# A change to a kernel

A Trainium2 kernel in raw Bass. Each change is traced through the code before it is run; then its result is given, and at the end why.

## The inputs

From the reference program:

~~~python
D_MODEL = 1024
BATCH = 1
SEQ = 128
DEPTH = 2
DEC_BATCH = 1
DEC_SEQ = 128
PAST_LEN = 128
GRID_W = 64
N_MIXERS = 2
EPS = 1e-6
D_RNN = 1280
LRU_BLOCKS = 16
LRU_BLOCK = D_RNN // LRU_BLOCKS
CONV_W = 4
CONV_LEFT = 2
LRU_C = 8.0
N_HEADS = 8
HEAD_DIM = 64
V_DIM = 2 * HEAD_DIM
QK_W = N_HEADS * 2 * HEAD_DIM
ROPE_PAIRS = HEAD_DIM // 4
ROPE_THETA = 10000.0
Q_BLOCK = 128
N_EXPERTS = 64
N_GROUPS = 8
TOPK_GROUPS = 4
TOP_K = 8
D_EXPERT = 256
D_SHARED = 256
ROUTED_SCALE = 2.5
kernel_name = 'hybrid_rglru_diffattn_moe_diffusion_step'
_drawn_inputs = setup_inputs
def setup_inputs(seed: int = 0) -> dict:
    key = jax.random.key(seed)
    ks = jax.random.split(key, 32)
    n_lru = (DEPTH + N_MIXERS - 1) // N_MIXERS
    n_attn = DEPTH // N_MIXERS
    D = D_MODEL
    def nrm(k, shape, scale):
        return jax.random.normal(k, shape, jnp.float32) * scale
    u = jax.random.uniform(ks[15], (n_lru, 2, D_RNN), jnp.float32, 0.9, 0.999)
    return {
        'x_prompt': nrm(ks[0], (BATCH, SEQ, D), 1.0),
        'x_sample': nrm(ks[1], (DEC_BATCH, DEC_SEQ, D), 1.0),
        'c': nrm(ks[2], (DEC_BATCH, D), 1.0),
        'state_lru': nrm(ks[3], (DEC_BATCH, n_lru, 2, D_RNN), 0.5),
        'cache_k': nrm(ks[4], (DEC_BATCH, n_attn, PAST_LEN, N_HEADS, 2 * HEAD_DIM), 1.0),
        'cache_v': nrm(ks[5], (DEC_BATCH, n_attn, PAST_LEN, N_HEADS, V_DIM), 1.0),
        'c_ctx': nrm(ks[6], (D,), 1.0),
        'mod_w': nrm(ks[7], (DEPTH, D, 6 * D), 0.5 * D ** -0.5),
        'mod_b': nrm(ks[8], (DEPTH, 6 * D), 0.02),
        'norm_g': 1.0 + nrm(ks[9], (DEPTH, 4, D), 0.05),
        'lru_w_in': nrm(ks[10], (n_lru, D, 2 * D_RNN), D ** -0.5),
        'lru_conv_w': nrm(ks[11], (n_lru, CONV_W, D_RNN), CONV_W ** -0.5),
        'lru_conv_b': nrm(ks[12], (n_lru, D_RNN), 0.02),
        'lru_gate_w': nrm(ks[13], (n_lru, 2, 2, LRU_BLOCKS, LRU_BLOCK, LRU_BLOCK), LRU_BLOCK ** -0.5),
        'lru_gate_b': nrm(ks[14], (n_lru, 2, 2, D_RNN), 0.1),
        'lru_lambda': jnp.log(u) - jnp.log1p(-u),
        'lru_w_out': nrm(ks[16], (n_lru, D_RNN, D), D_RNN ** -0.5),
        'attn_w_qkv': nrm(ks[17], (n_attn, D, 3 * QK_W), D ** -0.5),
        'attn_lambda': nrm(ks[18], (n_attn, 4, HEAD_DIM), 0.1),
        'attn_subln': 1.0 + nrm(ks[19], (n_attn, V_DIM), 0.05),
        'attn_w_o': nrm(ks[20], (n_attn, N_HEADS * V_DIM, D), (N_HEADS * V_DIM) ** -0.5),
        'moe_router': nrm(ks[21], (DEPTH, D, N_EXPERTS), D ** -0.5),
        'moe_router_bias': nrm(ks[22], (DEPTH, N_EXPERTS), 0.01),
        'moe_w_gate': nrm(ks[23], (DEPTH, N_EXPERTS, D, D_EXPERT), D ** -0.5),
        'moe_w_up': nrm(ks[24], (DEPTH, N_EXPERTS, D, D_EXPERT), D ** -0.5),
        'moe_w_down': nrm(ks[25], (DEPTH, N_EXPERTS, D_EXPERT, D), D_EXPERT ** -0.5),
        'shared_w_gate': nrm(ks[26], (DEPTH, D, D_SHARED), D ** -0.5),
        'shared_w_up': nrm(ks[27], (DEPTH, D, D_SHARED), D ** -0.5),
        'shared_w_down': nrm(ks[28], (DEPTH, D_SHARED, D), D_SHARED ** -0.5),
    }
def setup_inputs(seed=0):
    import zlib
    import numpy as np
    out = dict(_drawn_inputs(seed))
    spreads = {}
    factors = {}
    for name, (base, spread) in spreads.items():
        noise = np.random.default_rng([zlib.crc32(name.encode()), seed]).standard_normal(out[name].shape)
        drawn = base * np.exp(spread * noise) if base else spread * noise
        out[name] = __import__('jax').numpy.asarray(drawn.astype(out[name].dtype))
    for name, factor in factors.items():
        out[name] = (out[name] * factor).astype(out[name].dtype)
    return out
~~~

## The kernel

This version passes the check below. Parts that the changes do not touch are left out, as marked.

~~~python
import math
from collections import namedtuple
from contextlib import ExitStack
import numpy as np
import concourse.bass as bass
from concourse import mybir
F32 = mybir.dt.float32
I32 = mybir.dt.int32
U32 = mybir.dt.uint32
BF16 = mybir.dt.bfloat16
ALU = mybir.AluOpType
ACT = mybir.ActivationFunctionType
AX = mybir.AxisListType.X
P = 128
NS = 2
T = NS * P
D = 1024
KD = D // P
R = 1280
KR = R // P
BLK = 80
HALF = 640
H = 8
HD = 64
E = 64
NG = 8
TOPG = 4
# ... lines 28 to 35 stand in the diff
LAM0 = 0.8 - 0.6 * math.exp(-0.3)
SCALE = HD ** -0.5
RING = 4
SLOT = 6144
# ... lines 40 to 45 left out
N_EXPERT = (36, 112)
# ... lines 47 to 49 left out
G_START = [0, 0, 128, 256, 384]
G_END = [256, 384, 512, 640, 640]
G_OFF = [0, 256, 640, 1024, 1408]
G_HALF = 1664
GATE_BANKS = (0, 1, 2, 3, 7)
XM_BANKS = (5, 6, 2, 3)
G_INPUTS = [[k for k in range(5) if G_START[k] <= c * P < G_END[k]] for c in range(5)]
# ... lines 57 to 63 stand in the diff
    c[:, C_TRI:C_TRI + P] = np.triu(np.ones((P, P)))
    c[:, C_ONE:C_ONE + P] = 1.0
    c[:, C_IOTA:C_IOTA + 64] = np.arange(64)
    c[:, C_E] = np.arange(P)
    c[:, C_EPS] = EPS
# ... lines 69 to 74 stand in the diff
    ar = (t // 64).astype(np.float32)[:, None] * freqs
    ac = (t % 64).astype(np.float32)[:, None] * freqs
# ... lines 77 to 79 left out
SEMAPHORES = """
# ... lines 81 to 86 left out
win_done gelu_ready xr_ready xc_ready gate_summed gates_ready tanh_exp_done q_ready m_ready
# ... lines 88 to 95 stand in the diff
""".split()
PAIR_SEMAPHORES = """
# ... lines 98 to 103 stand in the diff
        self.eng, self.sem, self.n = eng, sem, 0
    def keep(self, ins):
        ins.then_inc(self.sem, 1)
        self.n += 1
    def settle(self):
        self.eng.wait_ge(self.sem, self.n)
def slot_value(n):
    expert = [e for n0 in N_EXPERT for e in range(n0, n0 + E)]
    silent = N_LEFT_OUT + tuple(range(N_GATE, N_GATE + RING))
    return sum(0 if m in silent else 32 if m in expert else 48 for m in range(n % RING, n + 1, RING))
def trunk(nc, a, outs):
    y_prompt, y_sample, new_state, new_k, new_v = outs
    ctx = ExitStack()
    with ctx:
        def sb(name, shape, dt=F32):
            return ctx.enter_context(nc.sbuf_tensor(name, shape, dt))
        sem = {name: ctx.enter_context(nc.semaphore(name)) for name in SEMAPHORES}
        s = namedtuple("Signals", SEMAPHORES)(**sem)
        extra = [namedtuple("Extra", ["loaded"] + PAIR_SEMAPHORES)(
            *[sem[f"x{L}_{n}"] for n in ["loaded"] + PAIR_SEMAPHORES]) for L in (0, 1)]
        ring = sb("ring", [P, RING, SLOT])
        con = sb("con", [P, C_N])
# ... lines 126 to 141 left out
        PS = ctx.enter_context(nc.psum_tensor("PS", [P, 8, 512], F32))
        ident, tri, ones = con[:, C_ID:C_ID + P], con[:, C_TRI:C_TRI + P], con[:, C_ONE:C_ONE + P]
        iota, ecol, epsc = con[:, C_IOTA:C_IOTA + 64], con[:, C_E:C_E + 1], con[:, C_EPS:C_EPS + 1]
# ... lines 145 to 176 left out
        xg, hE, hT2 = c(KD, P), c(F), c(2, P)
        c(D // 2)
# ... lines 179 to 194 stand in the diff
        shared_w = c(SLOT)
        oparts = [shared_w[:, q * (D // 2):(q + 1) * (D // 2)].bitcast(BF16) for q in range(3)]
# ... lines 197 to 203 stand in the diff
        qT, kT = c(H, NS, P), c(H, 3, P)
# ... lines 205 to 238 left out
        for st, dst in ((0, 2), (None, 0), (1, 1)):
# ... lines 240 to 244 left out
        def slot(n):
            return ring[:, n % RING]
        def loaded(eng, n):
# ... lines 248 to 256 left out
        def mod_copied(eng, m):
            if m in MOD_DVE:
                eng.wait_ge(s.mod_dve, MOD_DVE.index(m) + 1)
            if m in MOD_ACT:
                eng.wait_ge(s.mod_act, MOD_ACT.index(m) + 1)
# ... lines 262 to 268 left out
        def bc(ap, axis, n):
            v = ap.unsqueeze(axis)
            shape = list(v.shape)
            shape[axis] = n
# ... lines 273 to 278 stand in the diff
                with eng.If(count > 2):
                    with eng.Fori(1, XITEMS // 2) as i:
# ... lines 281 to 287 left out
        block = ctx.enter_context(nc.Block())
        @block.sync
        def _(eng):
            def load_rows(n, src, k, width):
                v = ring_view(n, k, width)
                done = sem[f"slot{n % RING}_loaded"]
# ... lines 294 to 296 left out
                else:
                    cut = {8: (0, 3, 6, 8), 5: (0, 2, 4, 5)}[k]
# ... lines 299 to 301 left out
            def load_gate_up(place, gate, up, done):
                v = place[:, 0:4096].rearrange("p (m n) -> p m n", m=2)
                for i, w in enumerate((gate, up)):
                    eng.dma_start(v[:, i, :], w.rearrange("(p k) f -> p (k f)", p=P)).then_inc(done, 16)
            def load_down(place, down, done):
                eng.dma_start(place[:, 4096:6144], down.rearrange("(p c) n -> p (c n)", p=P)).then_inc(done, 16)
            def load_shared(gate, up, down, done):
                v = shared_w[:, 0:4096].rearrange("p (k m f) -> p k m f", k=KD, m=2)
                for i, w in enumerate((gate, up)):
                    eng.dma_start(v[:, :, i, :], w.rearrange("(k p) f -> p k f", p=P)).then_inc(done, 16)
                eng.dma_start(shared_w[:, 4096:6144].rearrange("p (c n) -> p c n", c=2),
                              down.rearrange("(c p) n -> p c n", p=P)).then_inc(done, 16)
            def slot_sem(n):
                return sem[f"slot{n % RING}_loaded"]
            def moe_loads(L, free_router, free_shared, free_first):
# ... lines 317 to 320 left out
                for e in (3, 1, 0, 2) if L == 0 else (3, 0, 1, 2):
# ... lines 322 to 346 stand in the diff
            def load_mod(m):
# ... lines 348 to 352 left out
            for n in range(1, N_GATE):
                if n > RING:
                    eng.wait_ge(*used(n - RING))
# ... lines 356 to 361 left out
            for j in range(4):
# ... lines 363 to 365 left out
                src = a["lru_gate_w"][0, d, g].rearrange("(h b) i j -> b i h j", h=2)
                for b in range(8):
                    r = b * BLK
                    while r < (b + 1) * BLK:
                        k = r // P
                        end = min((k + 1) * P, (b + 1) * BLK)
                        col = G_OFF[k] + b * BLK - G_START[k]
                        eng.dma_start(store[r - k * P:end - k * P, :, col:col + BLK],
                                      src[b, r - b * BLK:end - b * BLK]).then_inc(sem[f"gate{j}_loaded"], 16)
# ... lines 375 to 388 left out
            for j in (2, 3, 0, 1, 4, 5):
# ... lines 390 to 396 stand in the diff
                          [:, :, j * 512:(j + 1) * 512], KD, 512)
# ... lines 398 to 412 left out
        def _(eng):
# ... lines 414 to 435 left out
        def _(eng):
            def mm(out, lhsT, rhs, first, last):
                return eng.matmul(out, lhsT, rhs, start=first, stop=last, skip_group_check=True)
# ... lines 439 to 550 left out
            def gather(sg_, j, Sb):
                eng.wait_ge(sg_.s_ready, j + 1)
                for half in range(2):
                    for i in range(4):
                        k = half * 4 + i
                        for part in range(3):
                            for st in range(NS):
                                ins = mm(PS[:, 6 + half, i * P:(i + 1) * P],
                                         parts[part][:, st * D + k * P:st * D + (k + 1) * P], Sb[:, st, :],
                                         part + st == 0, part + st == 3)
                    ins.then_inc(sg_.gathered, 1)
# ... lines 562 to 574 stand in the diff
                for fc in range(2):
                    ins = eng.transpose(PS[:, 7, fc * P:(fc + 1) * P], hE[:, fc * P:(fc + 1) * P], ident)
# ... lines 577 to 601 stand in the diff
                        ins = mm(PS[:, 2 * st + half, :], wT[buf][:, st * P:(st + 1) * P],
# ... lines 603 to 612 stand in the diff
                w = ring_view(N_ROUTER[L], KD, E)
                for k in range(KD):
# ... lines 615 to 631 left out
                for fc in range(2):
# ... lines 633 to 637 left out
                    if fc == 0:
                        eng.wait_ge(s.router_copied, L + 1)
                        eng.wait_ge(s.xm_dve, 2 * L + 1)
                        eng.wait_ge(s.mask_ready, L + 1)
                        mm(PS[:, 4, 0:E], tri, mask[:, 0, :], True, True)
                        mm(PS[:, 4, E:2 * E], ones, mask[:, 0, :], True, False)
# ... lines 644 to 672 stand in the diff
                    for half in range(2):
                        for fc in range(2):
# ... lines 675 to 713 stand in the diff
                mm(PS[:, 7, 0:64], ident, ones[:, 0:64], True, True).then_inc(s.y_done, 1)
# ... lines 715 to 802 left out
        def _(eng):
# ... lines 804 to 901 left out
            def copy_gathered(sg_, j):
                eng.wait_ge(sg_.gathered, 2 * j + 1)
                eng.copy(xg[:, 0:4, :].rearrange("p k n -> p (k n)"), PS[:, 6, :]).then_inc(sg_.xg_act, 1)
# ... lines 905 to 910 left out
            def moe(L):
# ... lines 912 to 928 left out
                eng.copy(parts[1], x32).then_inc(s.xm_act, 1)
# ... lines 930 to 954 stand in the diff
                    copy_hidden(xs, i)
                    copy_down(xs, i)
# ... lines 957 to 1014 left out
        def _(eng):
# ... lines 1016 to 1149 left out
            for d in range(2):
                eng.wait_ge(s.ix_ready, d + 1)
                for c in range(KR):
# ... lines 1153 to 1156 left out
                    for st in range(NS):
                        cut = slice(st * P, (st + 1) * P)
# ... lines 1159 to 1163 left out
                    if d:
# ... lines 1165 to 1167 left out
                        eng.tensor_tensor(gel[:, c, :], gel[:, c, :], HF[:, c, :], ALU.mult).then_inc(s.yT_ready, 1)
# ... lines 1169 to 1177 left out
            for n in range(4):
                L, q = divmod(n, 2)
                dve.keep(eng.tensor_tensor(gg[:, n], modT[:, L, 24 * q + 16:24 * q + 24],
                                           bc(gvec(L, 2 * q + 1), 2, NS), ALU.mult))
            dve.settle()
# ... lines 1183 to 1213 stand in the diff
            def rest_of_down(sg_, j):
# ... lines 1215 to 1219 left out
            def lowest_of_down(sg_, j):
                eng.wait_ge(sg_.o_act, 3 * j + 3)
                eng.tensor_tensor(oparts[2], orest, oparts[1], ALU.subtract).then_inc(sg_.o_dve, 1)
# ... lines 1223 to 1271 left out
            def moe(L):
# ... lines 1273 to 1280 left out
                def shared_hidden(fc):
# ... lines 1282 to 1342 stand in the diff
                        rest_of_down(s, j)
# ... lines 1344 to 1357 stand in the diff
                    rest_of_down(xs, i)
# ... lines 1359 to 1362 left out
            def rope_in_place(w):
                src = qkv[:, w, 1].rearrange("p (h a b j) -> p h a b j", h=2 * H, a=2, b=2)
# ... lines 1365 to 1370 left out
                src = qkv[:, w, 1].rearrange("p (h d) -> p h d", h=2 * H)
                dve.keep(eng.tensor_tensor(src, src, bc(con[:, C_COS:C_COS + HD], 1, 2 * H), ALU.mult))
                dve.settle()
                eng.tensor_tensor(qkv[:, w, 1], qkv[:, w, 1], rope[:, w], ALU.add).then_inc(s.roped, 1)
# ... lines 1375 to 1460 left out
~~~

## The check

Each version is built for the chip and then run in the instruction-level simulator with its race detector on. The run must end, and the outputs must be finite and agree with the reference within bounds. A version can fail by a data race, a semaphore race, a deadlock, NaN or inf, wrong values, a read of memory that it has not written, or a refusal by the build. The simulator fills memory that was never written with NaN and refuses most reads of bytes that still belong to an earlier tile.

## Change 1, to the kernel above

~~~diff
--- before.py
+++ after.py
@@ -28,8 +28,29 @@
 F = 256
 SLOTS = 64
 XITEMS = T * 8 // SLOTS
-ITEMS = E + XITEMS
-PAIRS = E // 2
+STATIC = 4
+BODY = "BABABABD"
+ROUNDS = 3
+PASSES = 2 + ROUNDS * len(BODY)
+COLS = 4 * PASSES
+ITEMS = COLS + 2 * XITEMS
+SUBS = {"A": (0, 0, 1, 1), "B": (0, 0, 1, 2), "D": (0, 0, 0, 1)}
+FIRST = [sum(SUBS[q][-1] + 1 for q in BODY[:i]) for i in range(len(BODY))]
+PER_ROUND = sum(SUBS[q][-1] + 1 for q in BODY)
+def column_ranks():
+    big, mid = iter(range(STATIC, STATIC + ROUNDS)), iter(range(STATIC + ROUNDS, E))
+    lanes = [[(0, 2), (1, 2)], [(2, 2), (3, 2)]]
+    n_mid = ROUNDS * (BODY.count("B") + 2 * BODY.count("A"))
+    small = iter(range(STATIC + ROUNDS + n_mid, E))
+    for _ in range(ROUNDS):
+        for kind in BODY:
+            if kind == "A":
+                lanes.append([(next(mid), 2), (next(mid), 2)])
+            elif kind == "B":
+                lanes.append([(next(mid), 2), (next(small), 1), (next(small), 1)])
+            else:
+                lanes.append([(next(big), 3), (next(small), 1)])
+    return [(rank, block) for places in lanes for rank, blocks in places for block in range(blocks)]
 EPS = 1e-6
 ROUTED = 2.5
 BIG = 3.0e38
@@ -57,7 +78,11 @@
 C_ID, C_TRI, C_ONE, C_IOTA, C_E, C_EPS, C_COS, C_SIN = 0, 128, 256, 384, 448, 449, 450, 514
 C_SEL = 578
 C_FOLD = 580
-C_N = 644
+C_RANK = 644
+C_PLACE = C_RANK + COLS
+C_KEY = C_PLACE + COLS
+C_STEP = C_KEY + 1
+C_N = C_STEP + 4
 def constants():
     c = np.zeros((P, C_N), np.float32)
     c[:, C_ID:C_ID + P] = np.eye(P)
@@ -69,6 +94,11 @@
     c[:, C_FOLD:C_FOLD + E] = np.tile(np.eye(E), (2, 1))
     for stream in range(NS):
         c[stream::32, C_SEL + stream] = 1.0
+    for i, (rank, block) in enumerate(column_ranks()):
+        c[:, C_RANK + i], c[:, C_PLACE + i] = rank, -1.0 - 32 * block
+    c[:, C_KEY] = E - 1 - np.arange(P)
+    c[0:STATIC, C_KEY] = 1e5 * (STATIC - np.arange(STATIC))
+    c[:, C_STEP:C_STEP + 4] = SLOTS * np.arange(4)
     pairs = HD // 4
     freqs = (10000.0 ** (-np.arange(pairs, dtype=np.float32) / pairs)).astype(np.float32)
     t = np.arange(P)
@@ -88,8 +118,8 @@
 ix_ready u_ready exps_done decay_ready yT_ready wout_half mixer_done
 state_ready state_turned state_copied state_stored rms_out x_new
 logits_done scores_ready xm_turned xm_dve xm_act xm_pool sh_summed sh_silu sh_h router_summed router_copied
-mask_ready ranks_done pos_ready nb_ready hi_done m_cols_ready ppT_turned ppT_ready
-xtable_done xtable_ready
+mask_ready ranks_done pos_ready plan_dve plan_pe ids_ready ppT_turned ppT_ready
+xtable_ready
 lam_ready qkv_summed qkv_act qkv_dve roped qk_turned qkT_act qkT_dve
 sc_done nm_ready p_ready w_ready wt_turned wt_ready pv_done o_copied o_squared o_rms o_normed oT_turned
 oT_act oT_dve wo_done kv_stored outputs_stored y_done
@@ -98,6 +128,8 @@
 s_ready gathered xg_act xg_dve gu_done silu_ready h_ready h_turned hT_ready down_done
 o_act o_dve wT_turned wT_ready scattered
 """.split()
+PLAN_DVE = {"keys_ready": 1, "cols_ready": 2, "nb_ready": 3, "m_cols_ready": 4}
+PLAN_PE = {"keys_spread": 1, "ids_done": 2, "hi_done": 3, "table_done": 4, "extra_done": 5}
 SEMAPHORES += PAIR_SEMAPHORES + [f"x{L}_{n}" for L in (0, 1) for n in ["loaded"] + PAIR_SEMAPHORES]
 class Steps:
     def __init__(self, eng, sem):
@@ -179,16 +211,18 @@
         S = [c(P).bitcast(BF16).rearrange("p (s n) -> p s n", s=NS) for _ in range(2)]
         wT = [c(P).bitcast(BF16) for _ in range(2)]
         wslot = c(8)
-        posI, com3 = c(ITEMS, NS), c(3 * ITEMS * NS // 2).bitcast(BF16).rearrange("p (s e q) -> p s e q", s=NS, q=3)
-        com_rest = c(NS, E)
+        posL, com3 = c(ITEMS, NS), c(3 * ITEMS * NS // 2).bitcast(BF16).rearrange("p (s e q) -> p s e q", s=NS, q=3)
+        com_rest = c(NS, COLS)
         shg, shh = c(2, T), c(2, T)
         scores, sel, masked, rep, mask, comb, pp = (c(NS, E) for _ in range(7))
         gtop = c(NS, NG, 8)
         gsc, gm8, idxf, gmask = c(NS, NG), c(NS, 8), c(NS, 8), c(NS, NG)
         eq = c(NS, NG, TOPG)
         wsum = c(NS, 2)
-        nb = c(1, 8)
-        M, bM = c(32), c(32)
+        nb = c(1, 16)
+        M, Mx, bM = c(COLS), c(XITEMS), c(XITEMS)
+        key, above = c(E), c(E)
+        xtab_place = c(COLS + XITEMS + 8)
         ppT, combT = c(T), c(T)
         sg = c(F)
         logitsT = sg
@@ -197,7 +231,8 @@
         orest = shared_w[:, 3 * (D // 2):3 * (D // 2) + D]
         ident16 = sb("ident16", [P, P // 2])[:, :].bitcast(BF16)
         idx = sb("idx", [P, NS, 8], U32)
-        xtab = sb("xtab", [1, 64], I32)
+        xtab = xtab_place.bitcast(I32)
+        X_IDS, X_COUNT = COLS, COLS + XITEMS
         c = Carve()
         qkv = c(3, NS, D)
         kv_c = c(2, D)
@@ -273,6 +308,12 @@
             return v.to_broadcast(shape)
         def ring_view(n, k, width):
             return slot(n)[:, 0:k * width].rearrange("p (k n) -> p k n", k=k)
+        ID_COL = [4 * i + SUBS[kind].index(q) for i, kind in enumerate(BODY) for q in range(SUBS[kind][-1] + 1)]
+        FREED = [(0, 1), (2, 3)] + [[m + RING for m in range(FIRST[i], FIRST[i] + SUBS[kind][-1] + 1)
+                                     if m + RING < PER_ROUND] for i, kind in enumerate(BODY[:-1])]
+        def lanes(kind, first):
+            cut = {"A": (0, 64, 128), "B": (0, 64, 96, 128), "D": (0, 64, 96, 128)}[kind]
+            return [(lo, hi - lo, (first + SUBS[kind][lo // 32]) % RING) for lo, hi in zip(cut, cut[1:])]
         def extra_pairs(eng, count, body):
             with eng.If(count > 0):
                 body(0)
@@ -322,25 +363,30 @@
                     eng.wait_ge(*free_first[e])
                     load_gate_up(ring[:, e], a["moe_w_gate"][L, e], a["moe_w_up"][L, e], slot_sem(e))
                     load_down(ring[:, e], a["moe_w_down"][L, e], sem[f"down{e}_loaded"])
-                with eng.Fori(1, E // RING) as it:
-                    for i in range(2):
-                        eng.wait_ge(s.gu_done, it * 2 + (L * PAIRS + i - 1))
-                        for q in (2 * i, 2 * i + 1):
-                            load_gate_up(ring[:, q], a["moe_w_gate"][L, it * RING + q], a["moe_w_up"][L, it * RING + q],
-                                         slot_sem(q))
-                        eng.wait_ge(s.down_done, it * 4 + 2 * (L * PAIRS + i - 1))
-                        for q in (2 * i, 2 * i + 1):
-                            load_down(ring[:, q], a["moe_w_down"][L, it * RING + q], sem[f"down{q}_loaded"])
+                eng.wait_ge(s.ids_ready, L + 1)
+                with eng.Fori(0, ROUNDS) as it:
+                    for p in range(len(BODY)):
+                        done = it * len(BODY) + (L * PASSES + p + 1)
+                        taken = FREED[p]
+                        experts = [eng.value_load(xtab[0:1, bass.ds(it * 4 * len(BODY) + (2 * 4 + ID_COL[m]), 1)],
+                                                  min_val=0, max_val=E - 1) for m in taken]
+                        eng.wait_ge(s.gu_done, done)
+                        for m, e in zip(taken, experts):
+                            load_gate_up(ring[:, m % RING], a["moe_w_gate"][L, e], a["moe_w_up"][L, e],
+                                         slot_sem(m % RING))
+                        eng.wait_ge(s.down_done, it * 2 * len(BODY) + 2 * (L * PASSES + p + 1))
+                        for m, e in zip(taken, experts):
+                            load_down(ring[:, m % RING], a["moe_w_down"][L, e], sem[f"down{m % RING}_loaded"])
             def extra_loads(L):
                 xs = extra[L]
-                eng.wait_ge(s.down_done, 2 * ((L + 1) * PAIRS - 1))
+                eng.wait_ge(s.down_done, 2 * (L + 1) * PASSES)
                 eng.wait_ge(s.xtable_ready, L + 1)
-                count = eng.value_load(xtab[0:1, 32:33], min_val=0, max_val=XITEMS)
+                count = eng.value_load(xtab[0:1, X_COUNT:X_COUNT + 1], min_val=0, max_val=XITEMS)
                 def load_pair(i):
                     if not isinstance(i, int):
                         eng.wait_ge(xs.down_done, i * 2)
                     for q in range(2):
-                        e = eng.value_load(xtab[0:1, bass.ds(i * 2 + q, 1)], min_val=0, max_val=E - 1)
+                        e = eng.value_load(xtab[0:1, bass.ds(i * 2 + (X_IDS + q), 1)], min_val=0, max_val=E - 1)
                         load_gate_up(ring[:, q], a["moe_w_gate"][L, e], a["moe_w_up"][L, e], xs.loaded)
                         load_down(ring[:, q], a["moe_w_down"][L, e], xs.loaded)
                 extra_pairs(eng, count, load_pair)
@@ -390,7 +436,7 @@
                 if j < 2:
                     eng.wait_ge(s.y_done, 1)
                 elif j < 4:
-                    eng.wait_ge(s.down_done, 2 * PAIRS)
+                    eng.wait_ge(s.down_done, 2 * PASSES)
                 else:
                     eng.wait_ge(s.qkv_summed, 2 * (j - 3))
                 load_rows(N_QKV + j, a["attn_w_qkv"][0].rearrange("(k p) n -> p k n", p=P)
@@ -562,13 +608,12 @@
             def gate_up(sg_, j, places, wait_loaded):
                 eng.wait_ge(sg_.xg_act, j + 1)
                 eng.wait_ge(sg_.xg_dve, j + 1)
-                wait_loaded(0)
-                wait_loaded(1)
+                wait_loaded()
                 for k in range(KD):
-                    for e in range(2):
-                        w = ring[:, places[e], 0:4096].rearrange("p (m k f) -> p k m f", m=2, k=KD)
-                        ins = mm(PS[e * 64:(e + 1) * 64, 6, :].rearrange("p (m f) -> p m f", m=2),
-                                 xg[:, k, e * 64:(e + 1) * 64], w[:, k], k == 0, k == KD - 1)
+                    for lo, n, q in places:
+                        w = ring[:, q, 0:4096].rearrange("p (m k f) -> p k m f", m=2, k=KD)
+                        ins = mm(PS[lo:lo + n, 6, :].rearrange("p (m f) -> p m f", m=2),
+                                 xg[:, k, lo:lo + n], w[:, k], k == 0, k == KD - 1)
                 ins.then_inc(sg_.gu_done, 1)
             def turn_hidden(sg_, j):
                 eng.wait_ge(sg_.h_ready, j + 1)
@@ -577,25 +622,24 @@
                 ins.then_inc(sg_.h_turned, 1)
             def down(sg_, j, places, wait_loaded):
                 eng.wait_ge(sg_.hT_ready, j + 1)
-                wait_loaded(0)
-                wait_loaded(1)
+                wait_loaded()
                 for half in range(2):
                     for fc in range(2):
-                        for e in range(2):
+                        for lo, n, q in places:
                             at = 4096 + fc * D + half * 512
-                            ins = mm(PS[e * 64:(e + 1) * 64, 4 + half, :], hT2[:, fc, e * 64:(e + 1) * 64],
-                                     ring[:, places[e], at:at + 512], fc == 0, fc == 1)
+                            ins = mm(PS[lo:lo + n, 4 + half, :], hT2[:, fc, lo:lo + n],
+                                     ring[:, q, at:at + 512], fc == 0, fc == 1)
                     ins.then_inc(sg_.down_done, 1)
             def turn_slots(sg_, item, j, buf):
                 eng.wait_ge(sg_.s_ready, j + 1)
                 eng.wait_ge(sg_.xg_dve, j + 1)
                 for st in range(NS):
                     mm(PS[:, 7, 256 + st * P:256 + (st + 1) * P], S[buf][:, st, :], ident16, st == 0, True)
-                    ins = mm(PS[:, 7, 0:6], S[buf][:, st, :],
-                             com3[:, st, bass.ds(item, 2), :].rearrange("p e q -> p (e q)"), False, st == 1)
+                    ins = mm(PS[:, 7, 0:12], S[buf][:, st, :],
+                             com3[:, st, bass.ds(item, 4), :].rearrange("p e q -> p (e q)"), False, st == 1)
                 ins.then_inc(sg_.wT_turned, 1)
             def scatter(sg_, j, st, buf):
-                eng.wait_ge(sg_.wT_ready, 3 * j + 1)
+                eng.wait_ge(sg_.wT_ready, 5 * j + 1)
                 for part in range(3):
                     eng.wait_ge((sg_.o_act, sg_.o_act, sg_.o_dve)[part], 3 * j + (2, 3, 3)[part])
                     for half in range(2):
@@ -603,10 +647,16 @@
                                  oparts[part][:, half * 512:(half + 1) * 512], False, False)
                 ins.then_inc(sg_.scattered, 1)
             def moe(L):
-                def static_gate_up(it, i):
-                    places = (2 * i, 2 * i + 1)
-                    gate_up(s, L * PAIRS + it * 2 + i, places, lambda e: eng.wait_ge(
-                        sem[f"slot{places[e]}_loaded"], it * 32 + slot_value(N_EXPERT[L] + places[e])))
+                def pass_gate_up(j, places, turn):
+                    def wait_loaded():
+                        for q, times in turn:
+                            eng.wait_ge(sem[f"slot{q}_loaded"], times * 32 + slot_value(N_EXPERT[L] + q))
+                    gate_up(s, j, places, wait_loaded)
+                def pass_down(j, places, turn):
+                    def wait_loaded():
+                        for q, times in turn:
+                            eng.wait_ge(sem[f"down{q}_loaded"], times * 16 + (L * 256 + 16))
+                    down(s, j, places, wait_loaded)
                 n = 2 * L + 1
                 norm_in(n)
                 loaded(eng, N_ROUTER[L])
@@ -644,29 +694,39 @@
                         mm(PS[:, 4, E:2 * E], tri, mask[:, 1, :], False, True)
                         mm(PS[0:E, 5, 0:1], mask[:, 0, :], ones[:, 0:1], True, False)
                         mm(PS[0:E, 5, 0:1], mask[:, 1, :], ones[:, 0:1], False, True).then_inc(s.ranks_done, 1)
-                eng.wait_ge(s.nb_ready, L + 1)
-                mm(PS[0:E, 5, 8:9], tri[0:E, 0:E], nb[0:E, 0, 4:5], True, True)
-                mm(PS[0:1, 5, 16:17], nb[0:E, 0, 4:5], ones[0:E, 0:1], True, True).then_inc(s.hi_done, 1)
                 eng.wait_ge(s.xm_act, 4 * (L + 1))
                 eng.wait_ge(s.xm_pool, 2 * (L + 1))
-                gather(s, L * PAIRS, S[0])
+                gather(s, L * PASSES, S[0])
+                eng.wait_ge(s.plan_dve, PLAN_DVE["keys_ready"] + 4 * L)
+                mm(PS[0:E, 5, 64:128], ones[0:E, 0:E], key[0:E, :], True, True).then_inc(s.plan_pe, 1)
                 eng.wait_ge(s.pos_ready, L + 1)
                 for st in range(NS):
                     eng.transpose(PS[0:E, 4, st * P:(st + 1) * P], pp[:, st, :], ident)
                     ins = eng.transpose(PS[0:E, 4, 256 + st * P:256 + (st + 1) * P], comb[:, st, :], ident)
                 ins.then_inc(s.ppT_turned, 1)
-                turn_slots(s, 0, L * PAIRS, 0)
-                static_gate_up(0, 0)
+                turn_slots(s, 0, L * PASSES, 0)
+                eng.wait_ge(s.plan_dve, PLAN_DVE["cols_ready"] + 4 * L)
+                mm(PS[0:1, 5, 128:128 + COLS], ecol[0:E, :], M[0:E, :], True, True).then_inc(s.plan_pe, 1)
+                pass_gate_up(L * PASSES, lanes("A", 0), [(0, 0), (1, 0)])
+                eng.wait_ge(s.plan_dve, PLAN_DVE["nb_ready"] + 4 * L)
+                mm(PS[0:E, 5, 8:9], tri[0:E, 0:E], nb[0:E, 0, 4:5], True, True)
+                mm(PS[0:1, 5, 16:17], nb[0:E, 0, 4:5], ones[0:E, 0:1], True, True).then_inc(s.plan_pe, 1)
                 sum_ggb(n, (2, 3, 2, 3))
-                eng.wait_ge(s.m_cols_ready, L + 1)
                 eng.wait_ge(s.ppT_ready, L + 1)
-                mm(PS[0:1, 5, 128:160], ecol[0:E, :], M[0:E, :], True, True)
-                for st in range(NS):
-                    mm(PS[:, 5, st * 32:(st + 1) * 32], ppT[0:E, st * P:(st + 1) * P], M[0:E, :], True, False)
-                    mm(PS[:, 5, st * 32:(st + 1) * 32], ones[0:E, :], bM[0:E, :], False, True)
-                    ins = mm(PS[:, 5, 64 + st * 32:64 + (st + 1) * 32], combT[0:E, st * P:(st + 1) * P],
+                for st in range(NS):
+                    at = st * 2 * COLS
+                    mm(PS[:, 4, at:at + COLS], ppT[0:E, st * P:(st + 1) * P], M[0:E, :], True, True)
+                    ins = mm(PS[:, 4, at + COLS:at + 2 * COLS], combT[0:E, st * P:(st + 1) * P],
                              M[0:E, :], True, True)
-                ins.then_inc(s.xtable_done, 1)
+                ins.then_inc(s.plan_pe, 1)
+                eng.wait_ge(s.plan_dve, PLAN_DVE["m_cols_ready"] + 4 * L)
+                mm(PS[0:1, 5, 256:288], ecol[0:E, :], Mx[0:E, :], True, True)
+                for st in range(NS):
+                    at = 288 + st * 64
+                    mm(PS[:, 5, at:at + 32], ppT[0:E, st * P:(st + 1) * P], Mx[0:E, :], True, False)
+                    mm(PS[:, 5, at:at + 32], ones[0:E, :], bM[0:E, :], False, True)
+                    ins = mm(PS[:, 5, at + 32:at + 64], combT[0:E, st * P:(st + 1) * P], Mx[0:E, :], True, True)
+                ins.then_inc(s.plan_pe, 1)
                 eng.wait_ge(s.sh_h, 2 * (L + 1))
                 w = shared_w[:, 4096:6144].rearrange("p (c n) -> p c n", c=2)
                 for st in range(NS):
@@ -675,39 +735,39 @@
                             ins = mm(PS[:, 2 * st + half, :], shh[:, fc, st * P:(st + 1) * P],
                                      w[:, fc, half * 512:(half + 1) * 512], fc == 0, False)
                 eng.wait_ge(s.xtable_ready, L + 1)
-                def group(it, first, last):
-                    for i in range(2):
-                        j = L * PAIRS + it * 2 + i
-                        places = (2 * i, 2 * i + 1)
-                        more = not (last and i == 1)
-                        if not (first and i == 0):
-                            static_gate_up(it, i)
-                        if not (first and i == 0):
-                            scatter(s, j - 1, 0, (i + 1) % 2)
-                        turn_hidden(s, j)
-                        if not (first and i == 0):
-                            scatter(s, j - 1, 1, (i + 1) % 2)
-                        if more:
-                            eng.wait_ge(s.hT_ready, j + 1)
-                            gather(s, j + 1, S[(i + 1) % 2])
-                        down(s, j, places, lambda e: eng.wait_ge(
-                            sem[f"down{places[e]}_loaded"], it * 16 + (L * 256 + 16)))
-                        if more:
-                            turn_slots(s, it * 4 + 2 * i + 2, j + 1, (i + 1) % 2)
-                group(0, True, False)
-                with eng.Fori(1, PAIRS // 2 - 1) as it:
-                    group(it, False, False)
-                group(PAIRS // 2 - 1, False, True)
-                for st in range(NS):
-                    scatter(s, (L + 1) * PAIRS - 1, st, 1)
+                def one_pass(j, i, places, turn, item, first=False, more=True):
+                    if not first:
+                        pass_gate_up(j, places, turn)
+                        for st in range(NS):
+                            scatter(s, j - 1, st, (i + 1) % 2)
+                    turn_hidden(s, j)
+                    if more:
+                        eng.wait_ge(s.hT_ready, j + 1)
+                        gather(s, j + 1, S[(i + 1) % 2])
+                    pass_down(j, places, turn)
+                    if more:
+                        turn_slots(s, item + 4, j + 1, (i + 1) % 2)
+                def one_round(it, last):
+                    for i, kind in enumerate(BODY):
+                        used_ = range(FIRST[i], FIRST[i] + SUBS[kind][-1] + 1)
+                        one_pass(it * len(BODY) + (L * PASSES + 2 + i), i, lanes(kind, FIRST[i]),
+                                 [(m % RING, it * (PER_ROUND // RING) + (1 + m // RING)) for m in used_],
+                                 it * 4 * len(BODY) + 4 * (2 + i), more=not (last and i == len(BODY) - 1))
+                for i in range(2):
+                    one_pass(L * PASSES + i, i, lanes("A", 2 * i), [(2 * i, 0), (2 * i + 1, 0)], 4 * i, first=i == 0)
+                with eng.Fori(0, ROUNDS - 1) as it:
+                    one_round(it, False)
+                one_round(ROUNDS - 1, True)
+                for st in range(NS):
+                    scatter(s, (L + 1) * PASSES - 1, st, 1)
                 xs = extra[L]
-                count = eng.value_load(xtab[0:1, 32:33], min_val=0, max_val=XITEMS)
+                count = eng.value_load(xtab[0:1, X_COUNT:X_COUNT + 1], min_val=0, max_val=XITEMS)
                 def extra_pair(i):
                     gather(xs, i, S[0])
-                    turn_slots(xs, i * 2 + E, i, 0)
-                    gate_up(xs, i, (0, 1), lambda e: eng.wait_ge(xs.loaded, i * 96 + 96))
+                    turn_slots(xs, i * 4 + COLS, i, 0)
+                    gate_up(xs, i, lanes("A", 0), lambda: eng.wait_ge(xs.loaded, i * 96 + 96))
                     turn_hidden(xs, i)
-                    down(xs, i, (0, 1), lambda e: None)
+                    down(xs, i, lanes("A", 0), lambda: None)
                     for st in range(NS):
                         scatter(xs, i, st, 0)
                 extra_pairs(eng, count, extra_pair)
@@ -930,25 +990,25 @@
                 for fc in range(2):
                     eng.wait_ge(s.sh_summed, 2 * L + fc + 1)
                     eng.activation(shg[:, fc, :], PS[:, fc, 0:T], ACT.Silu).then_inc(s.sh_silu, 1)
-                copy_gathered(s, L * PAIRS)
+                copy_gathered(s, L * PASSES)
                 eng.wait_ge(s.ppT_turned, L + 1)
                 act.keep(eng.copy(ppT[0:E, :], PS[0:E, 4, 0:T]))
                 eng.copy(combT[0:E, :], PS[0:E, 4, T:2 * T]).then_inc(s.ppT_ready, 1)
                 copy_ggb(n, (2, 3, 2, 3))
                 def group(it, last):
                     for i in range(2):
-                        j = L * PAIRS + it * 2 + i
+                        j = L * PASSES + it * 2 + i
                         silu(s, j)
                         copy_hidden(s, j)
                         if not (last and i == 1):
                             copy_gathered(s, j + 1)
                         copy_down(s, j)
-                with eng.Fori(0, PAIRS // 2 - 1) as it:
+                with eng.Fori(0, PASSES // 2 - 1) as it:
                     group(it, False)
-                group(PAIRS // 2 - 1, True)
+                group(PASSES // 2 - 1, True)
                 xs = extra[L]
                 eng.wait_ge(s.xtable_ready, L + 1)
-                count = eng.value_load(xtab[0:1, 32:33], min_val=0, max_val=XITEMS)
+                count = eng.value_load(xtab[0:1, X_COUNT:X_COUNT + 1], min_val=0, max_val=XITEMS)
                 def extra_pair(i):
                     copy_gathered(xs, i)
                     silu(xs, i)
@@ -1183,31 +1243,31 @@
             diagonals(0)
             residual(0)
             def one_hots(sg_, item, j, buf):
-                eng.tensor_tensor(S[buf].rearrange("p s (e n) -> p s e n", e=2),
-                                  bc(bc(iota, 1, 2), 1, NS),
-                                  bc(posI[:, bass.ds(item, 2), :].rearrange("p e s -> p s e"), 3, 64),
+                eng.tensor_tensor(S[buf].rearrange("p s (e n) -> p s e n", e=4),
+                                  bc(bc(iota[:, 0:32], 1, 4), 1, NS),
+                                  bc(posL[:, bass.ds(item, 4), :].rearrange("p e s -> p s e"), 3, 32),
                                   ALU.is_equal).then_inc(sg_.s_ready, 1)
             def copy_slots(sg_, j, buf):
                 eng.wait_ge(sg_.wT_turned, j + 1)
                 eng.tensor_copy(wT[buf], PS[:, 7, 256:512]).then_inc(sg_.wT_ready, 1)
-                for e in range(2):
-                    eng.tensor_reduce(wslot[e * 64:(e + 1) * 64, 0:1], PS[e * 64:(e + 1) * 64, 7, 3 * e:3 * e + 3],
+                for e in range(4):
+                    eng.tensor_reduce(wslot[e * 32:(e + 1) * 32, 0:1], PS[e * 32:(e + 1) * 32, 7, 3 * e:3 * e + 3],
                                       AX, ALU.add).then_inc(sg_.wT_ready, 1)
             def hidden(sg_, j):
                 eng.wait_ge(sg_.silu_ready, j + 1)
-                eng.wait_ge(sg_.wT_ready, 3 * j + 3)
+                eng.wait_ge(sg_.wT_ready, 5 * j + 5)
                 eng.scalar_tensor_tensor(out=hE.rearrange("p (c q) -> p c q", c=2),
                                          in0=sg.rearrange("p (q c) -> p c q", c=2), scalar=wslot[:, 0:1],
                                          in1=PS[:, 6, F:2 * F].rearrange("p (q c) -> p c q", c=2),
                                          op0=ALU.mult, op1=ALU.mult).then_inc(sg_.h_ready, 1)
-            def weight_parts(items, src, rest):
-                dve.keep(eng.tensor_copy(com3[:, :, items, 0], src))
-                dve.settle()
-                dve.keep(eng.tensor_tensor(rest, src, com3[:, :, items, 0], ALU.subtract))
-                dve.settle()
-                dve.keep(eng.tensor_copy(com3[:, :, items, 1], rest))
-                dve.settle()
-                return eng.tensor_tensor(com3[:, :, items, 2], rest, com3[:, :, items, 1], ALU.subtract)
+            def weight_parts(c3, src, rest):
+                dve.keep(eng.tensor_copy(c3(0), src))
+                dve.settle()
+                dve.keep(eng.tensor_tensor(rest, src, c3(0), ALU.subtract))
+                dve.settle()
+                dve.keep(eng.tensor_copy(c3(1), rest))
+                dve.settle()
+                return eng.tensor_tensor(c3(2), rest, c3(1), ALU.subtract)
             def copy_gathered(sg_, j):
                 eng.wait_ge(sg_.gathered, 2 * j + 2)
                 eng.tensor_copy(xg[:, 4:8, :].rearrange("p k n -> p (k n)"), PS[:, 7, :]).then_inc(sg_.xg_dve, 1)
@@ -1282,61 +1342,93 @@
                     eng.wait_ge(s.sh_silu, 2 * L + fc + 1)
                     eng.tensor_tensor(shh[:, fc, :], shg[:, fc, :], PS[:, fc, T:2 * T], ALU.mult)\
                        .then_inc(s.sh_h, 1)
-                shared_hidden(0)
+                def places(first, end, sub):
+                    return posL[:, first + sub:end:2, :].rearrange("p e s -> p s e")
+                def paired(first, end):
+                    return lambda q: com3[:, :, first:end, q].rearrange("p s (e two) -> p s e two", two=2)
                 eng.wait_ge(s.ranks_done, L + 1)
                 dve.settle()
                 dve.keep(eng.tensor_tensor(pp, PS[:, 4, 0:NS * E].rearrange("p (s e) -> p s e", s=NS), mask,
                                            ALU.mult))
-                dve.settle()
-                dve.keep(weight_parts(slice(0, E), comb, com_rest))
-                eng.tensor_scalar(posI[:, 0:E, :].rearrange("p e s -> p s e"), pp, -1.0, None, ALU.add)\
-                   .then_inc(s.pos_ready, 1)
-                eng.wait_ge(s.ranks_done, L + 1)
-                for i in range(3):
-                    dve.keep(eng.tensor_scalar(nb[0:E, 0, i:i + 1], PS[0:E, 5, 0:1], float(SLOTS * (i + 1)), None,
-                                               ALU.is_gt))
-                dve.settle()
-                dve.keep(eng.tensor_tensor(nb[0:E, 0, 3:4], nb[0:E, 0, 0:1], nb[0:E, 0, 1:2], ALU.add))
-                dve.settle()
-                eng.tensor_tensor(nb[0:E, 0, 4:5], nb[0:E, 0, 3:4], nb[0:E, 0, 2:3], ALU.add).then_inc(s.nb_ready, 1)
-                eng.wait_ge(s.pos_ready, L + 1)
-                dve.settle()
-                one_hots(s, 0, L * PAIRS, 0)
+                dve.keep(eng.scalar_tensor_tensor(out=nb[0:E, 0, 8:9], in0=PS[0:E, 5, 0:1], scalar=float(E),
+                                                  in1=con[0:E, C_KEY:C_KEY + 1], op0=ALU.mult, op1=ALU.add))
+                dve.settle()
+                dve.keep(eng.tensor_scalar(places(0, 2 * STATIC, 0), pp[:, :, 0:STATIC], -1.0, None, ALU.add))
+                dve.keep(eng.tensor_scalar(places(0, 2 * STATIC, 1), pp[:, :, 0:STATIC], -33.0, None, ALU.add))
+                eng.tensor_scalar(key[0:E, :], ident[0:E, 0:E], nb[0:E, 0, 8:9], None, ALU.mult)\
+                   .then_inc(s.plan_dve, 1)
+                dve.settle()
+                one_hots(s, 0, L * PASSES, 0)
+                shared_hidden(0)
+                weight_parts(paired(0, 2 * STATIC), bc(comb[:, :, 0:STATIC], 3, 2),
+                             com_rest[:, :, 0:2 * STATIC].rearrange("p s (e two) -> p s e two", two=2))\
+                    .then_inc(s.pos_ready, 1)
+                copy_gathered(s, L * PASSES)
+                eng.wait_ge(s.plan_pe, PLAN_PE["keys_spread"] + 5 * L)
+                dve.keep(eng.tensor_scalar(above[0:E, :], PS[0:E, 5, 64:128], nb[0:E, 0, 8:9], None, ALU.is_gt))
+                dve.settle()
+                dve.keep(eng.tensor_reduce(nb[0:E, 0, 9:10], above[0:E, :], AX, ALU.add))
+                dve.settle()
+                eng.tensor_scalar(M[0:E, :], con[0:E, C_RANK:C_RANK + COLS], nb[0:E, 0, 9:10], None, ALU.is_equal)\
+                   .then_inc(s.plan_dve, 1)
+                eng.wait_ge(s.plan_pe, PLAN_PE["ids_done"] + 5 * L)
+                eng.tensor_copy(xtab[0:1, 0:COLS], PS[0:1, 5, 128:128 + COLS]).then_inc(s.ids_ready, 1)
+                eng.wait_ge(s.plan_dve, PLAN_DVE["cols_ready"] + 4 * L)
+                dve.keep(eng.tensor_reduce(nb[0:E, 0, 10:11], M[0:E, :], AX, ALU.add))
+                dve.settle()
+                dve.keep(eng.tensor_scalar(nb[0:E, 0, 11:12], nb[0:E, 0, 10:11], -32.0, None, ALU.mult))
+                dve.settle()
+                dve.keep(eng.tensor_tensor(nb[0:E, 0, 7:8], PS[0:E, 5, 0:1], nb[0:E, 0, 11:12], ALU.add))
+                dve.settle()
+                dve.keep(eng.tensor_scalar(nb[0:E, 0, 0:4], con[0:E, C_STEP:C_STEP + 4], nb[0:E, 0, 7:8], None,
+                                           ALU.is_lt))
+                dve.settle()
+                eng.tensor_reduce(nb[0:E, 0, 4:5], nb[0:E, 0, 0:4], AX, ALU.add).then_inc(s.plan_dve, 1)
+                copy_slots(s, L * PASSES, 0)
                 diagonals(n)
                 shared_hidden(1)
-                eng.wait_ge(s.hi_done, L + 1)
-                eng.wait_ge(s.nb_ready, L + 1)
+                eng.wait_ge(s.plan_pe, PLAN_PE["hi_done"] + 5 * L)
+                eng.wait_ge(s.plan_dve, PLAN_DVE["nb_ready"] + 4 * L)
                 dve.keep(eng.tensor_copy(nb[0:E, 0, 6:7], PS[0:E, 5, 8:9]))
-                dve.keep(eng.tensor_copy(xtab[0:1, 32:33], PS[0:1, 5, 16:17]))
+                dve.keep(eng.tensor_copy(xtab[0:1, X_COUNT:X_COUNT + 1], PS[0:1, 5, 16:17]))
                 dve.settle()
                 dve.keep(eng.tensor_tensor(nb[0:E, 0, 5:6], nb[0:E, 0, 6:7], nb[0:E, 0, 4:5], ALU.subtract))
                 dve.settle()
-                dve.keep(eng.tensor_scalar(M[0:E, :], iota[0:E, 0:32], nb[0:E, 0, 6:7], None, ALU.is_lt))
+                dve.keep(eng.tensor_scalar(Mx[0:E, :], iota[0:E, 0:32], nb[0:E, 0, 6:7], None, ALU.is_lt))
                 dve.keep(eng.tensor_scalar(bM[0:E, :], iota[0:E, 0:32], nb[0:E, 0, 5:6], None, ALU.is_lt))
                 dve.settle()
-                dve.keep(eng.tensor_tensor(M[0:E, :], M[0:E, :], bM[0:E, :], ALU.subtract))
-                dve.settle()
-                dve.keep(eng.tensor_scalar(bM[0:E, :], iota[0:E, 0:32], nb[0:E, 0, 5:6], 1.0, ALU.subtract, ALU.add))
-                dve.settle()
-                eng.scalar_tensor_tensor(out=bM[0:E, :], in0=bM[0:E, :], scalar=-float(SLOTS), in1=M[0:E, :],
-                                         op0=ALU.mult, op1=ALU.mult).then_inc(s.m_cols_ready, 1)
-                copy_gathered(s, L * PAIRS)
-                copy_slots(s, L * PAIRS, 0)
-                eng.wait_ge(s.xtable_done, L + 1)
-                dve.keep(eng.tensor_copy(xtab[0:1, 0:32], PS[0:1, 5, 128:160]))
-                dve.keep(eng.tensor_scalar(posI[:, E:ITEMS, :].rearrange("p e s -> p s e"),
-                                           PS[:, 5, 0:64].rearrange("p (s x) -> p s x", s=NS), -1.0, None, ALU.add))
-                weight_parts(slice(E, ITEMS), PS[:, 5, 64:128].rearrange("p (s x) -> p s x", s=NS),
-                             com_rest[:, :, 0:XITEMS]).then_inc(s.xtable_ready, 1)
+                dve.keep(eng.tensor_tensor(Mx[0:E, :], Mx[0:E, :], bM[0:E, :], ALU.subtract))
+                dve.settle()
+                dve.keep(eng.tensor_scalar(bM[0:E, :], iota[0:E, 0:32], nb[0:E, 0, 5:6], -float(SLOTS),
+                                           ALU.subtract, ALU.mult))
+                dve.settle()
+                eng.scalar_tensor_tensor(out=bM[0:E, :], in0=bM[0:E, :], scalar=nb[0:E, 0, 11:12], in1=Mx[0:E, :],
+                                         op0=ALU.add, op1=ALU.mult).then_inc(s.plan_dve, 1)
+                table = PS[:, 4, 0:4 * COLS].rearrange("p (s w e) -> p w s e", s=NS, w=2)
+                eng.wait_ge(s.plan_pe, PLAN_PE["table_done"] + 5 * L)
+                dve.keep(eng.tensor_tensor(posL[:, 2 * STATIC:COLS, :].rearrange("p e s -> p s e"),
+                                           table[:, 0, :, 2 * STATIC:],
+                                           bc(con[:, C_PLACE + 2 * STATIC:C_PLACE + COLS], 1, NS), ALU.add))
+                dve.keep(weight_parts(lambda q: com3[:, :, 2 * STATIC:COLS, q], table[:, 1, :, 2 * STATIC:],
+                                      com_rest[:, :, 2 * STATIC:COLS]))
+                eng.wait_ge(s.plan_pe, PLAN_PE["extra_done"] + 5 * L)
+                dve.keep(eng.tensor_copy(xtab[0:1, X_IDS:X_IDS + XITEMS], PS[0:1, 5, 256:288]))
+                table = PS[:, 5, 288:416].rearrange("p (s w x) -> p w s x", s=NS, w=2)
+                for sub in range(2):
+                    dve.keep(eng.tensor_scalar(places(COLS, ITEMS, sub), table[:, 0], -1.0 - 32 * sub, None, ALU.add))
+                dve.settle()
+                weight_parts(paired(COLS, ITEMS), bc(table[:, 1], 3, 2),
+                             com_rest[:, :, 0:2 * XITEMS].rearrange("p s (e two) -> p s e two", two=2))\
+                    .then_inc(s.xtable_ready, 1)
                 eng.wait_ge(s.xtable_ready, L + 1)
                 eng.wait_ge(s.pos_ready, L + 1)
                 dve.settle()
                 def group(it, last):
                     for i in range(2):
-                        j = L * PAIRS + it * 2 + i
-                        item = it * 4 + 2 * i
+                        j = L * PASSES + it * 2 + i
+                        item = it * 8 + 4 * i
                         if not (last and i == 1):
-                            one_hots(s, item + 2, j + 1, (i + 1) % 2)
+                            one_hots(s, item + 4, j + 1, (i + 1) % 2)
                         hidden(s, j)
                         if not (last and i == 1):
                             copy_gathered(s, j + 1)
@@ -1344,14 +1436,14 @@
                         if not (last and i == 1):
                             copy_slots(s, j + 1, (i + 1) % 2)
                         lowest_of_down(s, j)
-                with eng.Fori(0, PAIRS // 2 - 1) as it:
+                with eng.Fori(0, PASSES // 2 - 1) as it:
                     group(it, False)
-                group(PAIRS // 2 - 1, True)
+                group(PASSES // 2 - 1, True)
                 xs = extra[L]
-                eng.wait_ge(s.scattered, 2 * (L + 1) * PAIRS)
-                count = eng.value_load(xtab[0:1, 32:33], min_val=0, max_val=XITEMS)
+                eng.wait_ge(s.scattered, 2 * (L + 1) * PASSES)
+                count = eng.value_load(xtab[0:1, X_COUNT:X_COUNT + 1], min_val=0, max_val=XITEMS)
                 def extra_pair(i):
-                    one_hots(xs, i * 2 + E, i, 0)
+                    one_hots(xs, i * 4 + COLS, i, 0)
                     copy_gathered(xs, i)
                     copy_slots(xs, i, 0)
                     hidden(xs, i)
~~~

### Trace

1. Hunks in diff order.
 - Constants: STATIC=4, BODY of eight passes, ROUNDS=3, PASSES=2+24=26, COLS=104, ITEMS=168; tables SUBS, FIRST, PER_ROUND; `column_ranks`.
 - `con` gains rank, place, key and step columns.
 - Semaphores: `plan_dve` (4 per layer) and `plan_pe` (5 per layer) replace `nb_ready`, `hi_done`, `m_cols_ready`, `xtable_done`; `ids_ready` is new.
 - Carve: posL, com3 and com_rest are resized; Mx, key, above and xtab_place are added; xtab becomes a bitcast view.
 - Helpers ID_COL, FREED and `lanes` are added.
 - SP: expert loads run in a loop over ROUNDS and BODY, with expert ids read from xtab.
 - SP: `extra_loads` and the QKV wait use PASSES.
 - PE: `gate_up`, `down` and `turn_slots` take lanes (banks 4 to 7).
 - PE: the planning matmuls use banks 4 and 5, and the pass loop becomes `one_pass`/`one_round`.
 - ACT: PASSES replaces PAIRS.
 - DVE: one-hots of 32 slots, planning in `nb`, `M`, `Mx`, `bM`, and the pass loop.

2. `column_ranks`: does it yield 104 columns from 64 ranks? BODY holds four B, three A and one D. n_mid is 3*(4+6)=30, so mid covers ranks 7 to 36. Small covers 37 to 63, which is 27 ranks, and each round uses 4*2+1=9 of them. Big covers 4 to 6. Every pass yields four columns: A 2+2, B 2+1+1, D 3+1. No iterator runs out, and 26*4=104.

3. FIRST by hand: B takes three ring places, A two, and D two (`SUBS["D"][-1]+1`). FIRST is 0, 3, 5, 8, 10, 13, 15, 18 and PER_ROUND is 20, which is 5 per ring slot per round. The static four plus 3*20 gives 64 loads, 16 per slot. That agrees with `slot_value`, which counts 64 experts over four slots.

4. Lanes: B is cut into (0,64), (64,32) and (96,32) with subs 0, 1, 2. D has the same cuts with subs 0, 0, 1, so lane 96 belongs to the second expert. Output starts of 0, 64 and 96 are legal column tiles by the TensorE page of the Trainium skill. Each lane's `k == 0` clears bits only in its own quadrants, so the interleaved groups in bank 6 stay apart.

5. Planning order, PE against DVE: can they block each other? DVE signals keys_ready, does one_hots, `shared_hidden(0)`, pos_ready and `copy_gathered`, then waits for `keys_spread`. PE gathers, waits for keys_ready, writes bank 5 columns 64:128, waits for pos_ready, transposes and runs `turn_slots`. `turn_slots` needs s_ready and xg_dve, and both are issued by DVE before it depends on `cols_ready`. PE then writes the ids after `cols_ready`. `copy_slots` precedes `diagonals`, and its `wT_turned` comes before the ids matmul. No cycle appears here.

6. Bank 5: does PE write while DVE reads? DVE reads 0:1 before key, with a settle before the increment, so the 64:128 write follows. `above` is settled before `M` signals `cols_ready`. `nb` column 7, from column 0:1, is settled before `nb_ready`, and the 8:9 and 16:17 writes wait on that. Both of those reads are settled before `m_cols_ready`, which gates the 256:416 writes. Bank 4's table write waits for `ppT_ready`, which ACT raises from its second copy; the first copy's settlement is not visible, although both run on ACT's FIFO queue and touch a source that `ppT` feeds. The order of that first copy was the same kind of dependency before the change, so the printed lines decide no more here.

7. New bytes: are they written before they are read? `M`, `Mx`, `bM`, `key` and `above` are written over 0:E before being used over 0:E. com3 items 0 to 7 come from `pos_ready`; 8 to 103 and 104 to 167 come before `xtable_ready`, which PE awaits before any pass beyond the first. xtab ids 0 to 103 precede `ids_ready`, and SP waits for that. The carve's total cannot be formed from the printed lines.

8. SP loads: does every ring index m of a round have a load? The line is `FREED = [(0, 1), (2, 3)] + [[m + RING for m in range(FIRST[i], ...) if m + RING < PER_ROUND] for i, kind in enumerate(BODY[:-1])]`. BODY[:-1] has seven letters, so FREED has nine entries:
 - 0: 0,1
 - 1: 2,3
 - 2: 4,5,6
 - 3: 7,8
 - 4: 9,10,11
 - 5: 12,13
 - 6: 14,15,16
 - 7: 17,18
 - 8: 19

 The consumer is `for p in range(len(BODY))` with `taken = FREED[p]`, so p runs from 0 to 7. FREED[8] is never used. The loads per round are 2+2+3+2+3+2+3+2=19, and m=19 is missing.

9. Could m=19 be loaded elsewhere, for example at the next trip's p=0? That trip takes FREED[0]=(0,1) again, with the next round's columns. Nothing else in `moe_loads` touches slot 3 after the static load, and the extra loads signal `xs.loaded` and use slots 0 and 1. So slot 3 gets m=3, 7, 11, 15 per round, four loads in place of five.

10. PE side for pass D of round 0: `used_` is range(18,20) and `turn` is [(2, 0*5+1+4), (3, 0*5+1+4)]. PE waits `slot3_loaded >= 5*32 + slot_value(N_EXPERT[0]+3)`. The base value includes the static load. The loads that can land by then are the static one and m=3, 7, 11, 15, that is 4*32 above the base. The wait is 32 short.

11. Can SP still raise it? The next slot 3 load is m=3 of round 1, at it=1, p=1. It first waits `gu_done >= 1*8 + (0+1+1) = 10`. `gu_done` rises by one per `gate_up`. Static passes 0 and 1 and body passes 2 to 8 give 9. The tenth is pass 9, the D pass that is waiting on slot 3. Before that, it=1, p=0 waits for 9, which is met, then for `down_done >= 16+2=18`, which the downs of passes 0 to 8 meet. SP then stops at 10 and PE stops at slot 3.

12. Is the stall independent of data? Neither wait depends on the routing: BODY, FIRST and FREED are Python constants, and the thresholds follow from them. DVE and ACT then wait on PE (silu inputs), so they stop as well. Layer 0 never completes.

13. Passes before that point: pass 2 (B) needs slots 0, 1, 2 at times 1, loaded at p=0 and p=1. Pass 3 (A) needs m=3 and 4, loaded at p=1 and p=2; p=2 waits for `gu_done >= 3` and reuses slots freed by pass 2, and its downs wait for `down_done >= 6`. These progress. Pass 8 uses m=15, 16, 17; m=17 is loaded at p=7, after pass 7, which is in time. The first unmet wait is pass 9's.

14. Other new operands: in the final `weight_parts`, one input is PSUM and the other SBUF, so the two-PSUM-input rule holds. `tensor_reduce` over quadrants e*32 starts input and output at the same quadrant. Register use of the SP `value_load` calls cannot be settled from the printed lines.

15. Weighing: the missing load of ring index 19 in each round is certain on every schedule, and it leaves PE and SP waiting on each other in the first round of layer 0. No race or illegal operand was traced ahead of it; the unprinted carve total is the only open rival. The forecast is a hang.

Verdict before the run: it deadlocks (chance of passing: 3 in 100).

### Result

The version deadlocked.

~~~text
DeadlockException: Deadlock detected!
simulate(): machine quiescent with 42 timeline(s) still parked — deadlock:
  core 0 I-10936: parked on SemWait { wait: SyncWait { sync_type: semaphore, id: 210, ant_name: Some("gu_done"), wait_mode: sem_ge_reg, wait_value: None, wait_reg: Some("SP_tmp_310") }, receive_overhead_ns: 0 }
  core 0 I-11190: parked on SemWait { wait: SyncWait { sync_type: semaphore, id: 211, ant_name: Some("silu_ready"), wait_mode: sem_ge_reg, wait_value: None, wait_reg: Some("DVE_tmp_10080") }, receive_overhead_ns: 11 }
  core 0 I-1541: parked on SemWait { wait: SyncWait { sync_type: semaphore, id: 182, ant_name: Some("qkv_act"), wait_mode: sem_ge_imm, wait_value: Some(6), wait_reg: None }, receive_overhead_ns: 8 }
  core 0 I-3928: parked on SemWait { wait: SyncWait { sync_type: semaphore, id: 110, ant_name: Some("slot3_loaded"), wait_mode: sem_ge_reg, wait_value: None, wait_reg: Some("PE_tmp_3925") }, receive_overhead_ns: 29 }
[cut]
~~~

## Trying a fix

Steps 8 to 11 found this: PE is parked on `slot3_loaded` and SP on `gu_done`; `silu_ready` holds DVE behind PE. The message is cut. A repair must run `FREED[8]` each round; walking all of `FREED` does so, with its existing thresholds already right for the ninth entry.

~~~diff
--- before.py
+++ after.py
@@ -366,5 +366,5 @@
                 eng.wait_ge(s.ids_ready, L + 1)
                 with eng.Fori(0, ROUNDS) as it:
-                    for p in range(len(BODY)):
+                    for p in range(len(FREED)):
                         done = it * len(BODY) + (L * PASSES + p + 1)
                         taken = FREED[p]
~~~

At p=8 SP waits for `gu_done` 9 and `down_done` 18 in round 0, both met by pass 8, and loads m=19 into slot 3. The next round's p=0 has the same thresholds, so no new cycle arises. Each slot then gets 1+3*5=16 loads, as `slot_value` counts. What remains at risk is what the deadlock hid: later rounds, the extra passes, layer 1 and the final values. The traced counts make a pass likely. Chance of passing: 83 in 100.

The patched version passed the check.

The check passed with layer 0, later rounds and layer 1 behind it; the patched version was not run on a chip. The patch cures the fault: each round now issues all 20 loads, and nothing of the change is given up. In each round the pass of m=15 is the last to use slot 3 before m=19, and the ninth group waits for that pass's counts. That `silu_ready` holds DVE behind PE is likely; ACT's silu lines are left out.

## Why change 1 failed

The deciding rule comes from the code: a wait for a count cannot pass when too few increments can precede it. Before the change each trip of the load loop named all four slots, so every slot got one expert per trip and trip count matched consumption. The counts do not depend on timing or data, so a chip would hang too (not run).

The trace in hindsight. Steps 8 to 11 decided it, and their numbers recount correctly. The "64 loads, 16 per slot" of step 3 are what the passes wait for; the load code as changed names only 4+3*19=61.

Step 6 is false in part. "touch a source that `ppT` feeds": both ACT copies read PSUM bank 4, and `ppT` is the first copy's destination. For the table matmuls, "the same kind of dependency before the change" holds only for their read of `ppT`: behind `ppT_ready` they then wrote bank 5; now they write bank 4 itself, which the first copy reads.

The carve doubt of steps 7 and 15 is settled: the build reached simulation, and the patched version, with the same carve, passed. Step 1 is wrong that `turn_slots` takes lanes: its arguments are unchanged, and it reads four `com3` columns in place of two. The register question of step 14 stayed open in the trace, so step 15's "the only open rival" left it out; the program was built and ran. No second fault showed once the ninth group was loaded.

To carry over. For each wait on a count, count the increments that can come before it. Where a loop walks a list of load groups, check that it reaches every group that a consumer needs, and compare, for each ring slot, the loads that can be issued before a wait with the count waited for.
